# A change to a kernel

A Trainium2 kernel in raw Bass. Each change is traced through the code before it is run; then its result is given, and at the end why.

## The inputs

From the reference program:

~~~python
D_MODEL = 2048
BATCH = 1
SEQ = 256
DEPTH = 2
N_MIXERS = 2
N_HEADS = 16
HEAD_DIM = D_MODEL // N_HEADS
DSA_KV_HEADS = 4
DSA_GROUP = N_HEADS // DSA_KV_HEADS
IDX_HEADS = 16
IDX_DIM = 128
TOPK_MAX = 256
Q_BLOCK = 128
D_FF = 5632
CONV_WIDTH = 3
ROPE_THETA = 10000.0
NORM_EPS = 1e-6
N_A_LAYERS = (DEPTH + 1) // 2
N_B_LAYERS = DEPTH // 2
DSA_Q_COLS = N_HEADS * HEAD_DIM
DSA_KV_COLS = DSA_KV_HEADS * HEAD_DIM
DSA_QI_COLS = IDX_HEADS * IDX_DIM
DSA_KI_COLS = IDX_DIM
DSA_WI_COLS = IDX_HEADS
DSA_IN_COLS = DSA_Q_COLS + 2 * DSA_KV_COLS + DSA_QI_COLS + DSA_KI_COLS + DSA_WI_COLS
kernel_name = "hybrid_stickbreaking_dsa_convffn"
_drawn_inputs = setup_inputs
def setup_inputs(seed: int = 0) -> dict:
    key = jax.random.key(seed)
    ks = jax.random.split(key, 16)
    f32 = jnp.float32
    def nrm(k, shape, fan_in):
        return jax.random.normal(k, shape, f32) * (fan_in ** -0.5)
    def gain(k, shape):
        return 1.0 + 0.02 * jax.random.normal(k, shape, f32)
    return {
        "x": jax.random.normal(ks[0], (BATCH, SEQ, D_MODEL), f32),
        "attn_norm_g": gain(ks[1], (DEPTH, D_MODEL)),
        "ffn_norm_g": gain(ks[2], (DEPTH, D_MODEL)),
        "sb_w_qkv": nrm(ks[3], (N_A_LAYERS, D_MODEL, 3 * N_HEADS * HEAD_DIM), D_MODEL),
        "sb_w_o": nrm(ks[4], (N_A_LAYERS, N_HEADS * HEAD_DIM, D_MODEL), N_HEADS * HEAD_DIM),
        "dsa_w_in": nrm(ks[5], (N_B_LAYERS, D_MODEL, DSA_IN_COLS), D_MODEL),
        "dsa_q_norm_g": gain(ks[6], (N_B_LAYERS, HEAD_DIM)),
        "dsa_k_norm_g": gain(ks[7], (N_B_LAYERS, HEAD_DIM)),
        "dsa_ik_norm_g": gain(ks[8], (N_B_LAYERS, IDX_DIM)),
        "dsa_w_o": nrm(ks[9], (N_B_LAYERS, N_HEADS * HEAD_DIM, D_MODEL), N_HEADS * HEAD_DIM),
        "ffn_w_up": nrm(ks[10], (DEPTH, D_MODEL, 2 * D_FF), D_MODEL),
        "ffn_conv_w": nrm(ks[11], (DEPTH, CONV_WIDTH, 2 * D_FF), CONV_WIDTH),
        "ffn_conv_b": 0.01 * jax.random.normal(ks[12], (DEPTH, 2 * D_FF), f32),
        "ffn_w_down": nrm(ks[13], (DEPTH, D_FF, D_MODEL), D_FF),
    }
def setup_inputs(seed=0):
    import zlib
    import numpy as np
    out = dict(_drawn_inputs(seed))
    spreads = {}
    factors = {'dsa_q_norm_g': 8.0, 'dsa_k_norm_g': 8.0, 'dsa_ik_norm_g': 3.512, 'ffn_conv_b': 3.808}
    for name, (base, spread) in spreads.items():
        noise = np.random.default_rng([zlib.crc32(name.encode()), seed]).standard_normal(out[name].shape)
        drawn = base * np.exp(spread * noise) if base else spread * noise
        out[name] = __import__('jax').numpy.asarray(drawn.astype(out[name].dtype))
    for name, factor in factors.items():
        out[name] = (out[name] * factor).astype(out[name].dtype)
    return out
~~~

## The kernel

This version passes the check below. Parts that the changes do not touch are left out, as marked.

~~~python
from contextlib import ExitStack
import numpy as np
import concourse.bass as bass
from concourse import mybir
F32 = mybir.dt.float32
F32R = mybir.dt.float32r
ALU = mybir.AluOpType
ACT = mybir.ActivationFunctionType
AX = mybir.AxisListType
P = 128
D = 2048
T = 256
KT = D // P
# ... lines 14 to 21 left out
EPS = 1e-6
# ... lines 23 to 28 left out
WO = 4 * 8
# ... lines 30 to 39 left out
BASE_WO = (QKV0, L1_Q + 4 * PAIRS)
NPIECES = BASE_WO[1] + WO + UP + DN
GROUPS = 4 + 2 * UPG + 4
V_GAIN = 0
V_CONV = 4 * KT
V_DSA = V_CONV + 2 * UPG * 32
# ... lines 46 to 51 stand in the diff
            return to.enter_context(nc.sbuf_tensor(name, shape, dt))
        def sem(name):
            return ctx.enter_context(nc.semaphore(name))
        psum = ctx.enter_context(nc.psum_tensor("psum", [P, 8, 512], F32))
# ... lines 56 to 58 left out
        xres = sb("xres", [P, KT, T])
        xg = sb("xg", [P, KT, 2 * T], F32R)
        vecs = sb("vecs", [P, NV + 1])
        avg_d = sb("avg_d", [P, P])
        rs = sb("rs", [P, T + 2])
        part = sb("part", [P, 4, T])
        upad = sb("upad", [P, 4, T + 2])
        conv = sb("conv", [P, 4, T])
        gates = sb("gates", [P, 4, T])
# ... lines 68 to 71 left out
        cst = sb("cst", [P, NC], F32, att_ctx)
        idr = sb("idr", [P, P], F32R, att_ctx)
        with ExitStack() as l0:
            sbm_r = sb("sbm_r", [P, P], F32R, l0)
            rsq = sb("rsq", [P, T], F32, l0)
            tq = sb("tq", [P, 2, T], F32, l0)
            tk = sb("tk", [P, 2, T], F32, l0)
            q0 = sb("q0", [P, 2, T], F32, l0)
            k0 = sb("k0", [P, 2, T], F32, l0)
# ... lines 81 to 93 stand in the diff
        k_all = sb("k_all", [P, KVH, T], F32, l1)
        ki = sb("ki", [P, T], F32, l1)
        tu = sb("tu", [P, 2, T], F32, l1)
# ... lines 97 to 119 left out
        wi_s = sb("wi_s", [P, 2, NH], F32, l1)
        rcs = sb("rcs", [P, 2], F32, l1)
        raw_full = [sem(f"raw_full{s}") for s in range(RING)]
# ... lines 123 to 131 stand in the diff
        ub_copied, up_scaled, tap0, tap1, tap2 = sem("ub_copied"), sem("up_scaled"), sem("tap0"), sem("tap1"), sem("tap2")
        silu_ready, gated, h_hi, h_ready = sem("silu_ready"), sem("gated"), sem("h_hi"), sem("h_ready")
        up_sum = sem("up_sum")
        qb_copied, kb_copied, q_sum, k_sum = sem("qb_copied"), sem("kb_copied"), sem("q_sum"), sem("k_sum")
        q_scaled, k_scaled, q_hi, k_hi = sem("q_scaled"), sem("k_scaled"), sem("q_hi"), sem("k_hi")
        q_ready, k_ready, v_hi, v_ready = sem("q_ready"), sem("k_ready"), sem("v_hi"), sem("v_ready")
        sp_sum, sp_hi, aw_exp, aw_hi = sem("sp_sum"), sem("sp_hi"), sem("aw_exp"), sem("aw_hi")
        z_ready, az_ready, e_ready, l_ready, sp_ready = (sem(n) for n in ("z_ready", "az_ready", "e_ready", "l_ready", "sp_ready"))
        la_ready, a_ready, o_ready = sem("la_ready"), sem("a_ready"), sem("o_ready")
        att_hi, att_ready = sem("att_hi"), sem("att_ready")
        v1_ready, vcur_ready = sem("v1_ready"), sem("vcur_ready")
        tables_ready = sem("tables_ready")
        wi_copied, wi_sum, wi_turned, rcs_s, wis_ready = (sem(n) for n in ("wi_copied", "wi_sum", "wi_turned", "rcs_s", "wis_ready"))
        rb_copied, rb_sum, rb_u, rb_sq = sem("rb_copied"), sem("rb_sum"), sem("rb_u"), sem("rb_sq")
        ms_ready, ln_ready, rsn_ready = sem("ms_ready"), sem("ln_ready"), sem("rsn_ready")
        terms, roped, qr_ready = sem("terms"), sem("roped"), sem("qr_ready")
        lg_ready, rl_ready, sc_half, sc_ready = sem("lg_ready"), sem("rl_ready"), sem("sc_half"), sem("sc_ready")
        topk_s, early_zero = sem("topk_step"), sem("early_zero")
        s_ready, mx_ready, nm_ready, p_ready, rc_ready, pn_ready = (sem(n) for n in ("s_ready", "mx_ready", "nm_ready", "p_ready", "rc_ready", "pn_ready"))
        tr_ready, pt_ready, av_ready = sem("tr_ready"), sem("pt_ready"), sem("av_ready")
        wg = w_all.rearrange("n p k -> p n k")
        tri, neg_one = cst[:, C_TRI:C_TRI + P], cst[:, C_ONE:C_ONE + P]
# ... lines 154 to 161 stand in the diff
            return vecs[:, bass.ds(V_GAIN + m * KT + tile, 1)]
        def times(i, n):
            return 0 if i is None else i * n
        block = ctx.enter_context(nc.Block())
        @block.sync
# ... lines 167 to 172 stand in the diff
                    sp_q.wait_ge(lo_ready, i * RING + s + 1)
                    sp_q.dma_start(raw[:, s, :], wg[:, bass.ds(i * RING + RING + s, 1), :]).then_inc(raw_full[s], 16)
# ... lines 175 to 187 stand in the diff
                if c >= NPIECES:
                    return
                act.wait_ge(raw_full[c % RING], times(i, 16 * per // RING) + 16 * (c // RING + 1))
                if c >= RING or i is not None:
# ... lines 192 to 211 stand in the diff
                    act.wait_ge(x_ready, group)
                act.copy(part[:, :, :], psum[:, bank0:bank0 + 4, T:2 * T]).then_inc(b_copied, 1)
            def out_groups(base, per, m, e0=0, tail=None, head=None):
                for g in range(4):
                    for e in range(e0 if g == 0 else 0, per):
                        if head and g == 0:
                            head(e)
                        split(base + g * per + e + RING)
                        if tail and g == 0:
# ... lines 221 to 235 stand in the diff
                    act.wait_ge(gains_in, 16)
                norm(0, g)
            def l0_ab(j):
# ... lines 239 to 249 stand in the diff
            def l0_pair(j, i, per, first):
                for e in range(12):
                    split((0 if i is not None else 12 * j) + e + RING, i, per)
# ... lines 253 to 259 stand in the diff
                        l0_out(j - 1)
                    if e == 3:
                        act.wait_ge(piece_used, n0 + 4)
                        if not first:
                            act.wait_ge(q_ready, j)
                        act.copy(tq[:, :, :], psum[:, 0:2, T:2 * T]).then_inc(qb_copied, 1)
                    if e == 7:
                        act.wait_ge(piece_used, n0 + 8)
# ... lines 268 to 274 stand in the diff
                                act.wait_ge(z_ready, j)
                            act.copy(dst[:, :, 0, :], src[:, :, :]).then_inc(done, 1)
                    if e == 9:
# ... lines 278 to 293 stand in the diff
                        act.wait_ge(rs_ready, 1)
# ... lines 295 to 305 stand in the diff
            def l0_tail(e):
                if e == 1:
                    l0_ab(PAIRS - 1)
# ... lines 309 to 311 left out
            def conv_scalars(layer, i, val, k, j):
                return vecs[:, bass.ds(V_CONV + layer * UPG * 32 + times(i, 32) + val * 16 + k * 4 + j, 1)]
            def up_slot(layer, i, e, base):
                val = int(e >= 15)
                u = 2 * UPG * layer + 2 * i + val
                f = UPG * layer + i
                if e in (7, 15):
                    act.wait_ge(piece_used, base + 16 * i + e + 1)
                    act.copy(part[:, :, :], psum[:, 4 * val:4 * val + 4, T:2 * T]).then_inc(ub_copied, 1)
                if e in (8, 16):
                    act.wait_ge(up_scaled, u + 1)
                    for k in range(4):
                        last = act.activation(conv[:, k, :], upad[:, k, 0:T], ACT.Identity,
                                              scale=conv_scalars(layer, i, val, k, 0), bias=conv_scalars(layer, i, val, k, 3))
                    last.then_inc(tap0, 1)
                if e == 10:
                    act.wait_ge(tap2, u + 1)
                    act.activation(gates[:, :, :], conv[:, :, :], ACT.Silu).then_inc(silu_ready, 1)
                if e == 19:
                    act.wait_ge(gated, f + 1)
                    act.copy(hid[:, bass.ds(4 * i, 4), 0:T], gates[:, :, :]).then_inc(h_hi, 1)
            def mlp_layer(layer):
                base = BASE_WO[layer] + WO
                m = 1 + 2 * layer
                for e in range(7):
                    split(base + e + RING)
                    if e == 0:
                        norm(m, 3)
# ... lines 340 to 347 stand in the diff
                        up_slot(layer, i, e, base)
                out_groups(base + UP, FT // 2, 2 + 2 * layer, 7)
            mlp_layer(0)
            act.dma_start(cst[:, :], consts_in[:, 0:NC]).then_inc(cst_in, 16)
            def evac_index(B, bank0, last_piece):
                act.wait_ge(piece_used, last_piece + 1)
# ... lines 354 to 356 left out
                act.copy(tu[:, :, TI:T], psum[:, bank0:bank0 + 2, n:2 * n]).then_inc(rb_copied, 1)
            def evac(B, bank0, nh, last_piece, nb):
                act.wait_ge(piece_used, last_piece + 1)
                act.wait_ge(qr_ready, B)
                act.copy(tu[:, 0:nh, :], psum[:, bank0:bank0 + nh, T:2 * T]).then_inc(rb_copied, 1)
                if nb is not None:
                    act.wait_ge(rb_u, nb + 1)
                    act.activation(usq[:, 0:nh, :], tu[:, 0:nh, :], ACT.Square).then_inc(rb_sq, 1)
            def norm_scale(nh, nb):
                act.wait_ge(ms_ready, nb + 1)
                act.activation(rsn[:, 0:nh, :], psum[:, 5, 0:nh * T].rearrange("p (h t) -> p h t", h=nh), ACT.Ln, bias=eps_ap).then_inc(ln_ready, 1)
                act.wait_ge(ln_ready, nb + 1)
                act.activation(rsn[:, 0:nh, :], rsn[:, 0:nh, :], ACT.Exp, scale=-0.5).then_inc(rsn_ready, 1)
# ... lines 370 to 381 left out
            def prt_copy(t):
                act.wait_ge(tr_ready, t + 1)
                act.copy(prt[:, :, :], psum[:, 6:8, 0:384]).then_inc(pt_ready, 1)
            def out_hi(t):
                act.wait_ge(av_ready, t + 1)
                act.copy(att[:, bass.ds(2 * t, 2), 0:T], psum[:, 4, :].rearrange("p (h t) -> p h t", h=2)).then_inc(att_hi, 1)
            def set_v(g):
                act.copy(v_cur[:, :, :], v_all[:, :, bass.ds(g * P, P)]).then_inc(vcur_ready, 1)
            for e in range(4):
                split(L1_QI0 + e + RING)
                if e == 0:
                    norm(2, 3)
                    act.wait_ge(cst_in, 32)
                    act.copy(idr[:, :], ident).then_inc(id_ready, 1)
# ... lines 396 to 403 left out
            act.wait_ge(piece_used, L1_KI + 4)
            act.copy(wi_t[:, :], psum[:, 3, T:2 * T]).then_inc(wi_copied, 1)
# ... lines 406 to 433 left out
            act.wait_ge(piece_used, L1_V + 8)
# ... lines 435 to 463 left out
        def _(dve):
            def split(c, i=None, per=0):
                if c >= NPIECES:
# ... lines 467 to 472 stand in the diff
                    split(g)
                for k in range(4):
# ... lines 475 to 486 stand in the diff
                dve.wait_ge(acc_free, GROUPS * (o // 8) + (4 + 2 * UPG) * (o // 4 % 2) + g + 1)
                dve.tensor_tensor(xres[:, 4 * g:4 * g + 4, :], xres[:, 4 * g:4 * g + 4, :], part[:, :, :], ALU.add).then_inc(x_ready, 1)
            def out_groups(base, per, m, e0=0, tail=None, head=None):
                for g in range(4):
                    for e in range(e0 if g == 0 else 0, per):
                        if head and g == 0:
                            head(e)
                        split(base + g * per + e + RING)
                        if tail and g == 0:
# ... lines 496 to 502 stand in the diff
            def l0_out(j):
                dve.wait_ge(att_hi, j + 1)
                dst = att[:, bass.ds(2 * j, 2), :]
                dve.tensor_tensor(dst[:, :, T:2 * T], psum[:, 7, :].rearrange("p (h t) -> p h t", h=2), f32(dst[:, :, 0:T]),
# ... lines 507 to 520 stand in the diff
                        dve.wait_ge(rsq_ready, 1)
                    if e == 1 and not first:
                        l0_aw_lo(j - 1)
                    if e == 3 and not first:
                        l0_out(j - 1)
                    for at_e, b_done, tmp, summed, scale, dst, done, bank in (
                            (3, qb_copied, tq, q_sum, rsq[:, :], q0, q_scaled, 0), (7, kb_copied, tk, k_sum, rs[:, 0:T], k0, k_scaled, 2)):
# ... lines 528 to 546 stand in the diff
                                                            in1=f32(v_hl[:, st, 0, :]), op0=ALU.mult, op1=ALU.subtract)
                        last.then_inc(v_ready, 1)
            l0_pair(0, None, 0, True)
# ... lines 550 to 557 left out
            def conv_scalars(layer, i, val, k, j):
                return vecs[:, bass.ds(V_CONV + layer * UPG * 32 + times(i, 32) + val * 16 + k * 4 + j, 1)]
            def up_slot(layer, i, e):
                val = int(e >= 15)
                u = 2 * UPG * layer + 2 * i + val
                f = UPG * layer + i
                if e in (7, 15):
                    dve.wait_ge(ub_copied, u + 1)
                    dve.tensor_tensor(part[:, :, :], psum[:, 4 * val:4 * val + 4, 0:T], part[:, :, :], ALU.add).then_inc(acc_free, 1)
                    dve.wait_ge(acc_free, GROUPS * layer + 4 + 2 * i + val + 1)
                    dve.tensor_tensor(upad[:, :, 2:T + 2], part[:, :, :], over_heads(rs[:, 0:T], 4), ALU.mult).then_inc(up_scaled, 1)
                if e in (9, 17):
                    dve.wait_ge(tap0, u + 1)
                    for j, done in ((1, tap1), (2, tap2)):
# ... lines 572 to 574 left out
                        last.then_inc(done, 1)
                        dve.wait_ge(done, u + 1)
                if e == 18:
                    dve.wait_ge(silu_ready, f + 1)
                    dve.tensor_tensor(gates[:, :, :], gates[:, :, :], conv[:, :, :], ALU.mult).then_inc(gated, 1)
                if e == 20:
                    dve.wait_ge(h_hi, f + 1)
                    dst = hid[:, bass.ds(4 * i, 4), :]
                    dve.tensor_tensor(dst[:, :, T:2 * T], gates[:, :, :], f32(dst[:, :, 0:T]), ALU.subtract).then_inc(h_ready, 1)
            def mlp_layer(layer):
                base = BASE_WO[layer] + WO
                m = 1 + 2 * layer
                if layer == 0:
                    dve.wait_ge(pads_zero, 1)
                    dve.wait_ge(vecs_in_s, 16)
                for e in range(7):
# ... lines 591 to 593 left out
                    if e == 4:
                        recip(m)
                        dve.wait_ge(rs_ready, m + 1)
# ... lines 597 to 602 left out
            def evac_index(B, bank0):
                n = T - TI
                dve.wait_ge(rb_copied, B + 1)
                dve.tensor_tensor(tu[:, :, TI:T], psum[:, bank0:bank0 + 2, 0:n], tu[:, :, TI:T], ALU.add).then_inc(rb_sum, 1)
# ... lines 607 to 639 left out
            def rope_prev(B, kind, nb=None, parts=(0, 1)):
                if kind == "ki":
                    rope(B, 1, nb, rope_c[:, 2, :], rope_s[:, 2, :], ki[:, :].unsqueeze(1))
                elif kind == "qi":
                    first = isinstance(B, int) and B == 0
# ... lines 645 to 705 left out
            def out_lo(t):
                dve.wait_ge(att_hi, PAIRS + t + 1)
                dst = att[:, bass.ds(2 * t, 2), :]
# ... lines 709 to 745 left out
            dve.tensor_tensor(wi_t[:, :], psum[:, 3, 0:T], wi_t[:, :], ALU.add).then_inc(wi_sum, 1)
# ... lines 747 to 799 left out
            def l1_tail(e):
                if e in (0, 1):
                    rope_prev(18, "q", 10, (e,))
                if e == 2:
                    out_lo(6)
                if e == 5:
# ... lines 806 to 825 stand in the diff
                n = T - TI
                for ct in range(2):
                    out2 = psum[:, bank0 + ct, 0:2 * n].rearrange("p (a t) -> p a t", a=2)
                    for kk in range(4):
                        w = slice(kk * 256 + ct * P, kk * 256 + (ct + 1) * P)
                        both = xg[:, k0_ + kk, :].rearrange("p (a t) -> p a t", a=2)[:, :, TI:T]
                        mm(out2, w_hi[:, s, w], both, first and kk == 0)
                        last = mm(psum[:, bank0 + ct, 0:n], w_lo[:, s, w], xg[:, k0_ + kk, TI:T])
                last.then_inc(piece_used, 1)
            def proj_tokens(c, i, per, places, kts, k0_, cols, first):
                pe.wait_ge(lo_ready, times(i, per) + c + 1)
                s = c % RING
                for kk in range(kts):
                    w = slice(kk * cols, (kk + 1) * cols)
                    for th in range(2):
                        k = k0_ + kk
                        new = first and kk == 0 and places[th][1]
                        x_hi, x_lo = xg[:, k, th * P:(th + 1) * P], xg[:, k, T + th * P:T + (th + 1) * P]
                        mm(places[th][0], x_hi, w_hi[:, s, w], new)
                        mm(places[th][0], x_hi, w_lo[:, s, w])
# ... lines 846 to 859 stand in the diff
                    n = GROUPS * layer + n0 + g
                    if g >= 2 or n0:
                        pe.wait_ge(acc_free, n - 1)
# ... lines 863 to 869 stand in the diff
                pe.wait_ge(q_ready, j + 1)
                pe.wait_ge(k_ready, j + 1)
# ... lines 872 to 892 stand in the diff
                pe.wait_ge(v_ready, j + 1)
                if not (isinstance(j, int) and j == 0):
# ... lines 895 to 918 stand in the diff
                    if e == 9:
# ... lines 920 to 925 stand in the diff
            def l0_tail(e):
                if e == 1:
                    l0_tri(PAIRS - 1)
                if e == 3:
                    l0_av(PAIRS - 1)
            def wo0_ready(e):
                if e == 0:
                    pe.wait_ge(k_ready, PAIRS)
                pe.wait_ge(att_ready, e + 1)
            out_groups(BASE_WO[0], 0, 8, att, 0, wo0_ready, l0_tail)
            def up_body(layer, i, fi, base, m):
                for e in range(16):
# ... lines 938 to 944 stand in the diff
                    if m is not None and e == 4:
                        pe.wait_ge(acc_free, GROUPS * layer + 4)
                        stat(m, 4)
            def mlp_layer(layer):
                base = BASE_WO[layer] + WO
                up_body(layer, 0, None, base, 1 + 2 * layer)
                with pe.Fori(1, UPG) as i:
                    up_body(layer, i, i, base, None)
                out_groups(base + UP, layer, FT // 2, hid, 4 + 2 * UPG,
                           lambda e: pe.wait_ge(h_ready, UPG * layer + e // 2 + 1))
            mlp_layer(0)
            def mean_squares(nh, nb):
# ... lines 957 to 959 left out
                mm(psum[:, 5, 0:nh * T], avg_h, usq[:, 0:nh, :], True).then_inc(ms_ready, 1)
# ... lines 961 to 994 left out
            def values(t, n_v):
# ... lines 996 to 1000 left out
                mm(o[:, :, P:T], v_cur[:, 1, :], prt[:, :, T:384]).then_inc(av_ready, 1)
            def block1(B, i, per, par, prev_nh, prev_nb, t_log, t_score, g_score, t_tr, n_v, base):
# ... lines 1003 to 1010 left out
                for e in range(4):
                    if index:
                        proj_index(base + e, i, per, 2 * par, 4 * e, e == 0)
                    else:
                        proj(base + e, i, per, 2 * par, xg, 4, 4 * e, 256, e == 0)
# ... lines 1016 to 1021 left out
                    if e == 3:
                        if t_log is not None:
                            logits(t_log)
                        if t_tr is not None:
                            values(t_tr, n_v)
                        if t_score is not None:
# ... lines 1028 to 1034 stand in the diff
                if e == 0:
                    pe.wait_ge(acc_free, GROUPS)
                    stat(2, 4)
# ... lines 1038 to 1091 left out
def kernel(x, attn_norm_g, ffn_norm_g, sb_w_qkv, sb_w_o, dsa_w_in, dsa_q_norm_g, dsa_k_norm_g, dsa_ik_norm_g, dsa_w_o,
# ... lines 1093 to 1102 left out
    q, k, v, qi, kk, wi = np.split(win, np.cumsum([D, kv, kv, D, P]), axis=1)
# ... lines 1104 to 1118 left out
    vecs = np.concatenate(gains + [taps, np.stack(dsa, axis=1), np.full((P, 1), EPS, np.float32)], axis=1)
# ... lines 1120 to 1133 left out
~~~

## The check

Each version is built for the chip and then run in the instruction-level simulator with its race detector on. The run must end, and the outputs must be finite and agree with the reference within bounds. A version can fail by a data race, a semaphore race, a deadlock, NaN or inf, wrong values, a read of memory that it has not written, or a refusal by the build. The simulator fills memory that was never written with NaN and refuses most reads of bytes that still belong to an earlier tile.

## Change 1, to the kernel above

~~~diff
--- before.py
+++ after.py
@@ -46,6 +46,8 @@
 NV = V_DSA + 3
 C_TRI, C_ONE, C_AVG, C_ID, C_SBM, C_CM, C_COS, C_SIN = 0, 128, 256, 384, 512, 640, 1024, 1280
 NC = 1536
+ZN = 2 * (T + P)
+Z1 = 2 * T
 def build(nc, x_in, w_all, vecs_in, consts_in, out):
     with ExitStack() as ctx:
         def sb(name, shape, dt=F32, to=ctx):
@@ -81,13 +83,13 @@
             q_hl = sb("q_hl", [P, 2, 2, T], F32R, l0)
             k_hl = sb("k_hl", [P, 2, 2, T], F32R, l0)
             v_hl = sb("v_hl", [P, 2, 2, T], F32R, l0)
-            sp_hl = sb("sp_hl", [P, 2, 2, 384], F32R, l0)
-            aw_hl = sb("aw_hl", [P, 2, 2, 384], F32R, l0)
+            sp_hl = sb("sp_hl", [P, 2, ZN], F32R, l0)
+            aw_hl = sb("aw_hl", [P, 2, ZN], F32R, l0)
             tri_r = sb("tri_r", [P, P], F32R, l0)
             neg_r = sb("neg_r", [P, P], F32R, l0)
-            az = sb("az", [P, 2, 384], F32, l0)
-            sp = sb("sp", [P, 2, 384], F32, l0)
-            aw = sb("aw", [P, 2, 384], F32, l0)
+            az = sb("az", [P, ZN], F32, l0)
+            sp = sb("sp", [P, ZN], F32, l0)
+            aw = sb("aw", [P, ZN], F32, l0)
         l1 = att_ctx
         v_all = sb("v_all", [P, 2, 512], F32, l1)
         v_cur = sb("v_cur", [P, 2, P], F32, l1)
@@ -123,9 +125,10 @@
         hi_ready, lo_ready, piece_used = sem("hi_ready"), sem("lo_ready"), sem("piece_used")
         gains_in, vecs_in_s, avg_in, cst_in = sem("gains_loaded"), sem("vecs_loaded"), sem("avg_loaded"), sem("cst_loaded")
         x_loaded = [sem(f"x_loaded{g}") for g in range(4)]
-        stored, pads_zero, ones_set = sem("stored"), sem("pads_zero"), sem("ones_set")
+        stored, pads_zero, ones_set, warm_set = sem("stored"), sem("pads_zero"), sem("ones_set"), sem("warm_set")
+        xg_tile, col_done, tail_sum, tail_ready = sem("xg_tile"), sem("col_done"), sem("tail_sum"), sem("tail_ready")
         acc_free, b_copied = sem("acc_free"), sem("b_copied")
-        x_ready, sq_ready, sqsum_ready = sem("x_ready"), sem("sq_ready"), sem("sqsum_ready")
+        x_ready, sq_ready, sqsum_ready, fold_ready = sem("x_ready"), sem("sq_ready"), sem("sqsum_ready"), sem("fold_ready")
         xhi_ready, xg_ready = sem("xhi_ready"), sem("xg_ready")
         stat_ready, root_ready, rs_ready = sem("stat_ready"), sem("root_ready"), sem("rs_ready")
         rsq_ready, id_ready = sem("rsq_ready"), sem("id_ready")
@@ -154,8 +157,10 @@
         avg_h, ident = cst[:, C_AVG:C_AVG + P], cst[:, C_ID:C_ID + P]
         cmask = cst[:, C_CM:C_CM + 384]
         cos_t, sin_t = cst[:, C_COS:C_COS + T], cst[:, C_SIN:C_SIN + T]
+        z_all = psum[:, 5:7, :].rearrange("p b c -> p (b c)")[:, 0:ZN]
         THREE = ((0, 0), (0, 1), (1, 0))
         at, width = (0, 128), (128, 256)
+        early_sq = gates[:, :, :], conv[:, :, :], part[:, :, :], upad[:, :, 2:T + 2]
         def f32(ap):
             return ap.bitcast(F32)
         def gain(m, tile):
@@ -167,6 +172,8 @@
         def _(sp_q):
             for n in range(RING):
                 sp_q.dma_start(raw[:, n, :], wg[:, n, :]).then_inc(raw_full[n], 16)
+                sp_q.dma_start(xres[:, 4 * n:4 * n + 4, :], x_in[:, 4 * n:4 * n + 4, :]).then_inc(x_loaded[n], 16)
+            sp_q.dma_start(avg_d[:, :], consts_in[:, NC:NC + P]).then_inc(avg_in, 16)
             loops = (NPIECES - RING) // RING
             with sp_q.Fori(0, loops) as i:
                 for s in range(RING):
@@ -175,13 +182,17 @@
             for n in range(RING * (loops + 1), NPIECES):
                 sp_q.wait_ge(lo_ready, n - RING + 1)
                 sp_q.dma_start(raw[:, n % RING, :], wg[:, n, :]).then_inc(raw_full[n % RING], 16)
+            for ct in range(4):
+                sp_q.wait_ge(tail_ready, ct + 1)
+                sp_q.dma_start(out[:, 12 + ct, :], xres[:, 12 + ct, :]).then_inc(stored, 16)
+            sp_q.wait_ge(stored, 112)
         @block.gpsimd
         def _(pool):
+            pool.memset(part[:, 0:2, :], 0.0).then_inc(warm_set, 1)
             pool.memset(upad[:, :, 0:2], 0.0).then_inc(pads_zero, 1)
-            for g in range(4):
+            for g in range(3):
                 pool.wait_ge(x_ready, 12 + g + 1)
                 pool.dma_start(out[:, 4 * g:4 * g + 4, :], xres[:, 4 * g:4 * g + 4, :]).then_inc(stored, 16)
-            pool.wait_ge(stored, 64)
         @block.scalar
         def _(act):
             def split(c, i=None, per=0):
@@ -192,20 +203,21 @@
                     act.wait_ge(piece_used, times(i, per) + c - RING + 1)
                 act.copy(w_hi[:, c % RING, :], raw[:, c % RING, :]).then_inc(hi_ready, 1)
             def norm(m, g):
-                n = 4 * m + g
                 if m == 0:
                     split(g)
                     act.wait_ge(x_loaded[g], 16)
                 else:
-                    act.wait_ge(x_ready, n - 4 + 1)
+                    act.wait_ge(x_ready, 4 * (m - 1) + g + 1)
                 for k in range(4):
                     act.activation(xg[:, 4 * g + k, 0:T], xres[:, 4 * g + k, :], ACT.Copy, scale=gain(m, 4 * g + k)).then_inc(xhi_ready, 1)
-                if not (m == 0 and g == 0):
-                    act.wait_ge(sqsum_ready, n)
-                act.activation(conv[:, :, :], xres[:, 4 * g:4 * g + 4, :], ACT.Square).then_inc(sq_ready, 1)
+                if m:
+                    if g > 1:
+                        act.wait_ge(sqsum_ready, 3 * m + g - 1)
+                    act.activation(conv[:, :, :] if g else gates[:, :, :], xres[:, 4 * g:4 * g + 4, :], ACT.Square).then_inc(sq_ready, 1)
             def root(m, bank):
                 act.wait_ge(stat_ready, m + 1)
-                act.activation(rs[:, :], psum[:, bank, 0:T + 2], ACT.Sqrt, bias=eps_ap).then_inc(root_ready, 1)
+                n = T + 2 if m % 2 == 0 else T
+                act.activation(rs[:, 0:n], psum[:, bank, 0:n], ACT.Sqrt, bias=eps_ap).then_inc(root_ready, 1)
             def copy_b(group, bank0, last_piece):
                 act.wait_ge(piece_used, last_piece + 1)
                 if group:
@@ -221,15 +233,10 @@
                             tail(e)
                         if g and e == 0 and m < 4:
                             norm(m, g - 1)
-                    copy_b(4 * (m - 1) + g, 4 * (g % 2), base + g * per + per - 1)
+                    if m < 4 or g < 3:
+                        copy_b(4 * (m - 1) + g, 4 * (g % 2), base + g * per + per - 1)
             eps_ap = vecs[:, NV:NV + 1]
             act.dma_start(vecs[:, 0:V_CONV], vecs_in[:, 0:V_CONV]).then_inc(gains_in, 16)
-            act.dma_start(xres[:, 0:4, :], x_in[:, 0:4, :]).then_inc(x_loaded[0], 16)
-            for g in range(1, 4):
-                act.dma_start(xres[:, 4 * g:4 * g + 4, :], x_in[:, 4 * g:4 * g + 4, :]).then_inc(x_loaded[g], 16)
-            act.dma_start(avg_d[:, :], consts_in[:, NC:NC + P]).then_inc(avg_in, 16)
-            act.dma_start(vecs[:, V_CONV:], vecs_in[:, V_CONV:]).then_inc(vecs_in_s, 16)
-            act.dma_start(cst[:, :], consts_in[:, 0:NC]).then_inc(cst_in, 16)
             act.preload_act_table_set("natural_log_exp_and_others")
             for g in range(4):
                 if g == 0:
@@ -239,11 +246,11 @@
                 act.wait_ge(la_ready, j + 1)
                 if not isinstance(j, int) or j > 0:
                     act.wait_ge(a_ready, j)
-                act.activation(aw[:, :, :], psum[:, 5:7, 0:384], ACT.Exp).then_inc(aw_exp, 1)
+                act.activation(aw[:, :], z_all, ACT.Exp).then_inc(aw_exp, 1)
                 act.wait_ge(aw_exp, j + 1)
                 if not isinstance(j, int) or j > 0:
                     act.wait_ge(o_ready, j)
-                act.copy(aw_hl[:, :, 0, :], aw[:, :, :]).then_inc(aw_hi, 1)
+                act.copy(aw_hl[:, 0, :], aw[:, :]).then_inc(aw_hi, 1)
             def l0_out(j):
                 act.wait_ge(o_ready, j + 1)
                 act.copy(att[:, bass.ds(2 * j, 2), 0:T], psum[:, 7, :].rearrange("p (h t) -> p h t", h=2)).then_inc(att_hi, 1)
@@ -253,7 +260,20 @@
                     n0 = 12 * j
                     if e == 1 and not first:
                         l0_ab(j - 1)
-                    if e == 2 and first:
+                    if e == 0 and first:
+                        act.dma_start(cst[:, :], consts_in[:, 0:NC]).then_inc(cst_in, 16)
+                        act.dma_start(vecs[:, V_CONV:], vecs_in[:, V_CONV:]).then_inc(vecs_in_s, 16)
+                    if e < 2 and first:
+                        for g in (2 * e, 2 * e + 1):
+                            act.activation(early_sq[g], xres[:, 4 * g:4 * g + 4, :], ACT.Square).then_inc(sq_ready, 1)
+                    if e == 4 and first:
+                        act.wait_ge(cst_in, 16)
+                        act.copy(idr[:, :], ident)
+                        act.copy(tri_r[:, :], tri)
+                        act.copy(neg_r[:, :], neg_one)
+                        act.copy(sbm_r[:, :], cst[:, C_SBM:C_SBM + P]).then_inc(id_ready, 1)
+                    if e == 6 and first:
+                        act.wait_ge(vecs_in_s, 16)
                         root(0, 7)
                         act.preload_act_table_set("natural_log_exp_and_others")
                     if e == 3 and not first:
@@ -268,7 +288,7 @@
                         if not first:
                             act.wait_ge(k_ready, j)
                         act.copy(tk[:, :, :], psum[:, 2:4, T:2 * T]).then_inc(kb_copied, 1)
-                    for at_e, scaled, src, dst, done in ((4, q_scaled, q0, q_hl, q_hi), (8, k_scaled, k0, k_hl, k_hi)):
+                    for at_e, scaled, src, dst, done in ((7 if first else 4, q_scaled, q0, q_hl, q_hi), (8, k_scaled, k0, k_hl, k_hi)):
                         if e == at_e:
                             act.wait_ge(scaled, j + 1)
                             if not first:
@@ -278,16 +298,16 @@
                         act.wait_ge(z_ready, j + 1)
                         if not first:
                             act.wait_ge(sp_sum, j)
-                        act.activation(az[:, :, :], psum[:, 5:7, 0:384], ACT.Abs).then_inc(az_ready, 1)
+                        act.activation(az[:, :], z_all, ACT.Abs).then_inc(az_ready, 1)
                         act.wait_ge(az_ready, j + 1)
-                        act.activation(az[:, :, :], az[:, :, :], ACT.Exp, scale=-1.0).then_inc(e_ready, 1)
+                        act.activation(az[:, :], az[:, :], ACT.Exp, scale=-1.0).then_inc(e_ready, 1)
                         act.wait_ge(e_ready, j + 1)
-                        act.activation(az[:, :, :], az[:, :, :], ACT.Ln, bias=1.0).then_inc(l_ready, 1)
+                        act.activation(az[:, :], az[:, :], ACT.Ln, bias=1.0).then_inc(l_ready, 1)
                     if e == 11:
                         act.wait_ge(sp_sum, j + 1)
                         if not first:
                             act.wait_ge(la_ready, j)
-                        act.copy(sp_hl[:, :, 0, :], sp[:, :, :]).then_inc(sp_hi, 1)
+                        act.copy(sp_hl[:, 0, :], sp[:, :]).then_inc(sp_hi, 1)
                         act.wait_ge(piece_used, n0 + 12)
                         if not first:
                             act.wait_ge(o_ready, j)
@@ -295,11 +315,6 @@
                         for st in range(2):
                             last = act.activation(v_hl[:, st, 0, :], psum[:, 4, st * T:(st + 1) * T], ACT.Copy, scale=rs[:, T + st:T + st + 1])
                         last.then_inc(v_hi, 1)
-            act.wait_ge(cst_in, 16)
-            act.copy(idr[:, :], ident)
-            act.copy(tri_r[:, :], tri)
-            act.copy(neg_r[:, :], neg_one)
-            act.copy(sbm_r[:, :], cst[:, C_SBM:C_SBM + P]).then_inc(id_ready, 1)
             l0_pair(0, None, 0, True)
             with act.Fori(1, PAIRS) as i:
                 l0_pair(i, i, 12, False)
@@ -340,8 +355,6 @@
                     if e == 4:
                         root(m, 4)
                         act.preload_act_table_set("silu_and_others")
-                if layer == 0:
-                    act.wait_ge(vecs_in_s, 16)
                 with act.Fori(0, UPG) as i:
                     for e in range(7, 23):
                         split(base + e + RING, i, 16)
@@ -467,6 +480,11 @@
                     return
                 dve.wait_ge(hi_ready, times(i, per) + c + 1)
                 dve.tensor_tensor(w_lo[:, c % RING, :], raw[:, c % RING, :], f32(w_hi[:, c % RING, :]), ALU.subtract).then_inc(lo_ready, 1)
+            def fold(m):
+                dve.wait_ge(sqsum_ready, 3 * m + 3)
+                dve.tensor_tensor(gates[:, 0:2, :], gates[:, 0:2, :], gates[:, 2:4, :], ALU.add).then_inc(fold_ready, 1)
+                dve.wait_ge(fold_ready, 2 * m + 1)
+                dve.tensor_tensor(gates[:, 0, :], gates[:, 0, :], gates[:, 1, :], ALU.add).then_inc(fold_ready, 1)
             def norm(m, g):
                 n = 4 * m + g
                 if m == 0:
@@ -475,12 +493,26 @@
                     dve.wait_ge(xhi_ready, 4 * n + k + 1)
                     last = dve.scalar_tensor_tensor(out=xg[:, 4 * g + k, T:2 * T], in0=xres[:, 4 * g + k, :], scalar=gain(m, 4 * g + k),
                                                     in1=f32(xg[:, 4 * g + k, 0:T]), op0=ALU.mult, op1=ALU.subtract)
-                last.then_inc(xg_ready, 1)
-                dve.wait_ge(sq_ready, n + 1)
-                dve.tensor_reduce(gates[:, g, :], conv[:, :, :].rearrange("p k t -> p t k"), AX.X, ALU.add).then_inc(sqsum_ready, 1)
+                    if n == 0:
+                        last.then_inc(xg_tile, 1)
+                if n:
+                    last.then_inc(xg_ready, 1)
+                if m and g:
+                    dve.wait_ge(sq_ready, n + 1)
+                    if g > 1:
+                        dve.wait_ge(sqsum_ready, 3 * m + g - 1)
+                    dve.tensor_tensor(gates[:, :, :], gates[:, :, :], conv[:, :, :], ALU.add).then_inc(sqsum_ready, 1)
+                if m and g == 3:
+                    fold(m)
+            def early_sums(g):
+                dve.wait_ge(sq_ready, g + 1)
+                if g > 1:
+                    dve.wait_ge(sqsum_ready, g - 1)
+                dve.tensor_tensor(gates[:, :, :], gates[:, :, :], early_sq[g], ALU.add).then_inc(sqsum_ready, 1)
             def recip(m):
+                n = T + 2 if m % 2 == 0 else T
                 dve.wait_ge(root_ready, m + 1)
-                dve.reciprocal(rs[:, :], rs[:, :]).then_inc(rs_ready, 1)
+                dve.reciprocal(rs[:, 0:n], rs[:, 0:n]).then_inc(rs_ready, 1)
             def add_group(o, g, bank0):
                 dve.wait_ge(b_copied, o + 1)
                 dve.tensor_tensor(part[:, :, :], psum[:, bank0:bank0 + 4, 0:T], part[:, :, :], ALU.add).then_inc(acc_free, 1)
@@ -496,7 +528,14 @@
                             tail(e)
                         if g and e == 1 and m < 4:
                             norm(m, g - 1)
-                    add_group(4 * (m - 1) + g, g, 4 * (g % 2))
+                    if m < 4 or g < 3:
+                        add_group(4 * (m - 1) + g, g, 4 * (g % 2))
+            def add_last():
+                for ct in range(4):
+                    dve.wait_ge(col_done, ct + 1)
+                    dve.tensor_tensor(part[:, ct, :], psum[:, 4 + ct, 0:T], xres[:, 12 + ct, :], ALU.add).then_inc(tail_sum, 1)
+                    dve.wait_ge(tail_sum, ct + 1)
+                    dve.tensor_tensor(xres[:, 12 + ct, :], psum[:, 4 + ct, T:2 * T], part[:, ct, :], ALU.add).then_inc(tail_ready, 1)
             dve.wait_ge(gains_in, 16)
             for g in range(4):
                 norm(0, g)
@@ -507,14 +546,19 @@
                                   ALU.subtract).then_inc(att_ready, 1)
             def l0_aw_lo(j):
                 dve.wait_ge(aw_hi, j + 1)
-                dve.tensor_tensor(aw_hl[:, :, 1, :], aw[:, :, :], f32(aw_hl[:, :, 0, :]), ALU.subtract).then_inc(a_ready, 1)
+                dve.tensor_tensor(aw_hl[:, 1, :], aw[:, :], f32(aw_hl[:, 0, :]), ALU.subtract).then_inc(a_ready, 1)
             def over_heads(ap, n=2):
                 return ap.unsqueeze(1).to_broadcast([P, n, T])
             def l0_pair(j, i, per, first):
                 n0 = None if i is not None else 12 * j
                 for e in range(12):
                     split((0 if i is not None else 12 * j) + e + RING, i, per)
-                    if e == 2 and first:
+                    if e in (1, 2) and first:
+                        early_sums(e)
+                    if e == 3 and first:
+                        early_sums(3)
+                        fold(0)
+                    if e == 6 and first:
                         recip(0)
                         dve.wait_ge(rs_ready, 1)
                         dve.tensor_scalar(rsq[:, :], rs[:, 0:T], ATT_SCALE, None, ALU.mult).then_inc(rsq_ready, 1)
@@ -528,19 +572,20 @@
                         if e == at_e:
                             dve.wait_ge(b_done, j + 1)
                             dve.tensor_tensor(tmp[:, :, :], psum[:, bank:bank + 2, 0:T], tmp[:, :, :], ALU.add).then_inc(summed, 1)
+                        if e == (6 if first and at_e == 3 else at_e):
                             dve.wait_ge(summed, j + 1)
                             dve.tensor_tensor(dst[:, :, :], tmp[:, :, :], over_heads(scale), ALU.mult).then_inc(done, 1)
-                    for at_e, hi, src, dst, done in ((5, q_hi, q0, q_hl, q_ready), (8, k_hi, k0, k_hl, k_ready)):
+                    for at_e, hi, src, dst, done in ((7 if first else 5, q_hi, q0, q_hl, q_ready), (8, k_hi, k0, k_hl, k_ready)):
                         if e == at_e:
                             dve.wait_ge(hi, j + 1)
                             dve.tensor_tensor(dst[:, :, 1, :], src[:, :, :], f32(dst[:, :, 0, :]), ALU.subtract).then_inc(done, 1)
                     if e == 10:
                         dve.wait_ge(l_ready, j + 1)
-                        dve.scalar_tensor_tensor(out=sp[:, :, :], in0=psum[:, 5:7, 0:384], scalar=0.0, in1=az[:, :, :],
+                        dve.scalar_tensor_tensor(out=sp[:, :], in0=z_all, scalar=0.0, in1=az[:, :],
                                                  op0=ALU.max, op1=ALU.add).then_inc(sp_sum, 1)
                     if e == 11:
                         dve.wait_ge(sp_hi, j + 1)
-                        dve.tensor_tensor(sp_hl[:, :, 1, :], sp[:, :, :], f32(sp_hl[:, :, 0, :]), ALU.subtract).then_inc(sp_ready, 1)
+                        dve.tensor_tensor(sp_hl[:, 1, :], sp[:, :], f32(sp_hl[:, 0, :]), ALU.subtract).then_inc(sp_ready, 1)
                         dve.wait_ge(v_hi, j + 1)
                         for st in range(2):
                             last = dve.scalar_tensor_tensor(out=v_hl[:, st, 1, :], in0=psum[:, 4, st * T:(st + 1) * T], scalar=rs[:, T + st:T + st + 1],
@@ -806,20 +851,26 @@
                     out_lo(7)
             out_groups(BASE_WO[1], 8, 3, 0, l1_tail, l1_head)
             mlp_layer(1)
+            add_last()
         @block.tensor
         def _(pe):
             def mm(o, lhsT, rhs, start=False):
                 return pe.matmul(o, lhsT, rhs, start=start, stop=True, skip_group_check=True)
-            def proj(c, i, per, bank0, act_in, kts, k0_, cols, first):
+            def proj(c, i, per, bank0, act_in, kts, k0_, cols, first, by_tile=False, by_col=False):
                 pe.wait_ge(lo_ready, times(i, per) + c + 1)
                 s = c % RING
                 for ct in range(cols // P):
                     for kk in range(kts):
                         w = slice(kk * cols + ct * P, kk * cols + (ct + 1) * P)
                         k = k0_ + kk
+                        if by_tile and ct == 0:
+                            pe.wait_ge(xg_tile, kk + 1)
                         mm(psum[:, bank0 + ct, :], w_hi[:, s, w], act_in[:, k, :], first and kk == 0)
                         last = mm(psum[:, bank0 + ct, 0:T], w_lo[:, s, w], act_in[:, k, 0:T])
-                last.then_inc(piece_used, 1)
+                    if by_col:
+                        last.then_inc(col_done, 1)
+                if not by_col:
+                    last.then_inc(piece_used, 1)
             def proj_index(c, i, per, bank0, k0_, first):
                 pe.wait_ge(lo_ready, times(i, per) + c + 1)
                 s = c % RING
@@ -846,14 +897,13 @@
                         last = mm(places[th][0], x_lo, w_hi[:, s, w])
                 last.then_inc(piece_used, 1)
             def stat(m, bank):
-                pe.wait_ge(sqsum_ready, 4 * (m + 1))
+                pe.wait_ge(fold_ready, 2 * (m + 1))
                 if m == 0:
                     pe.wait_ge(avg_in, 16)
-                for g in range(4):
-                    mm(psum[:, bank, 0:T], avg_d[:, :], gates[:, g, :], g == 0)
-                for th in range(2):
-                    for g in range(4):
-                        last = mm(psum[:, bank, T + th:T + th + 1], gates[:, g, th * P:(th + 1) * P], avg_d[:, 0:1])
+                last = mm(psum[:, bank, 0:T], avg_d[:, :], gates[:, 0, :], True)
+                if m % 2 == 0:
+                    for th in range(2):
+                        last = mm(psum[:, bank, T + th:T + th + 1], gates[:, 0, th * P:(th + 1) * P], avg_d[:, 0:1])
                 last.then_inc(stat_ready, 1)
             def out_groups(base, layer, per, src, n0, ready, tail=None):
                 for g in range(4):
@@ -863,7 +913,8 @@
                     for e in range(per):
                         if g == 0:
                             ready(e)
-                        proj(base + g * per + e, None, 0, 4 * (g % 2), src, 2, 2 * e, 512, e == 0)
+                        final = layer and n0 and g == 3 and e == per - 1
+                        proj(base + g * per + e, None, 0, 4 * (g % 2), src, 2, 2 * e, 512, e == 0, by_col=final)
                         if tail and g == 0:
                             tail(e)
             def l0_logits(j):
@@ -872,21 +923,20 @@
                 if not (isinstance(j, int) and j == 0):
                     pe.wait_ge(a_ready, j)
                 for h in range(2):
-                    b = 5 + h
                     for n, (kp, qp) in enumerate(THREE):
-                        mm(psum[:, b, 0:T], k_hl[:, h, kp, 0:P], q_hl[:, h, qp, :], n == 0)
-                        mm(psum[:, b, T:384], k_hl[:, h, kp, P:T], q_hl[:, h, qp, P:T])
-                    mm(psum[:, b, 0:P], idr[:, :], sbm_r[:, :])
-                    last = mm(psum[:, b, T:384], idr[:, :], sbm_r[:, :])
-                last.then_inc(z_ready, 1)
+                        new = h == 0 and n == 0
+                        mm(psum[:, 5, h * T:(h + 1) * T], k_hl[:, h, kp, 0:P], q_hl[:, h, qp, :], new)
+                        mm(psum[:, 6, h * P:(h + 1) * P], k_hl[:, h, kp, P:T], q_hl[:, h, qp, P:T], new)
+                mask = sbm_r[:, :].unsqueeze(1).to_broadcast([P, 2, P])
+                mm(psum[:, 5, :].rearrange("p (h t) -> p h t", h=2)[:, :, 0:P], idr[:, :], mask)
+                mm(psum[:, 6, 0:T].rearrange("p (h t) -> p h t", h=2), idr[:, :], mask).then_inc(z_ready, 1)
             def l0_tri(j):
                 pe.wait_ge(sp_ready, j + 1)
-                for h in range(2):
-                    b = 5 + h
-                    for part_ in range(2):
-                        mm(psum[:, b, 0:T], tri_r[:, :], sp_hl[:, h, part_, 0:T])
-                        mm(psum[:, b, P:T], neg_r[:, :], sp_hl[:, h, part_, T:384])
-                        last = mm(psum[:, b, T:384], tri_r[:, :], sp_hl[:, h, part_, T:384])
+                late = psum[:, 5, :].rearrange("p (h t) -> p h t", h=2)[:, :, P:T]
+                for part_ in range(2):
+                    mm(psum[:, 5, :], tri_r[:, :], sp_hl[:, part_, 0:Z1])
+                    mm(late, neg_r[:, :], sp_hl[:, part_, Z1:ZN].rearrange("p (h t) -> p h t", h=2))
+                    last = mm(psum[:, 6, 0:T], tri_r[:, :], sp_hl[:, part_, Z1:ZN])
                 last.then_inc(la_ready, 1)
             def l0_av(j):
                 pe.wait_ge(a_ready, j + 1)
@@ -895,24 +945,25 @@
                     pe.wait_ge(att_ready, j)
                 for h in range(2):
                     for n, (vp, ap) in enumerate(THREE):
-                        mm(psum[:, 7, h * T:(h + 1) * T], v_hl[:, 0, vp, h * P:(h + 1) * P], aw_hl[:, h, ap, 0:T], h == 0 and n == 0)
-                        last = mm(psum[:, 7, h * T + P:(h + 1) * T], v_hl[:, 1, vp, h * P:(h + 1) * P], aw_hl[:, h, ap, T:384])
+                        mm(psum[:, 7, h * T:(h + 1) * T], v_hl[:, 0, vp, h * P:(h + 1) * P], aw_hl[:, ap, h * T:(h + 1) * T], h == 0 and n == 0)
+                        last = mm(psum[:, 7, h * T + P:(h + 1) * T], v_hl[:, 1, vp, h * P:(h + 1) * P],
+                                  aw_hl[:, ap, Z1 + h * P:Z1 + (h + 1) * P])
                 last.then_inc(o_ready, 1)
             def l0_pair(j, i, per, first):
                 c0 = 0 if i is not None else 12 * j
                 for e in range(12):
                     kind, q = e // 4, e % 4
-                    if first and kind == 0:
-                        pe.wait_ge(xg_ready, q + 1)
+                    if first and kind == 0 and q:
+                        pe.wait_ge(xg_ready, q)
                     if q == 0 and not first:
                         pe.wait_ge((q_ready, k_ready, v_ready)[kind], j)
                     if kind < 2:
-                        proj(c0 + e, i, per, 2 * kind, xg, 4, 4 * q, 256, q == 0)
+                        proj(c0 + e, i, per, 2 * kind, xg, 4, 4 * q, 256, q == 0, by_tile=first and e == 0)
                     else:
                         proj_tokens(c0 + e, i, per, ((psum[:, 4, 0:T], True), (psum[:, 4, T:2 * T], False)), 4, 4 * q, 256, q == 0)
                     if e == 1 and not first:
                         l0_tri(j - 1)
-                    if e == 2 and first:
+                    if e == 6 and first:
                         stat(0, 7)
                     if e == 3 and not first:
                         l0_av(j - 1)
@@ -920,6 +971,9 @@
                         if first:
                             pe.wait_ge(id_ready, 1)
                         l0_logits(j)
+            pe.wait_ge(warm_set, 1)
+            for n in range(7):
+                mm(psum[:, 7, 0:T], part[:, 0, 0:P], part[:, 1, :], True)
             l0_pair(0, None, 0, True)
             with pe.Fori(1, PAIRS) as i:
                 l0_pair(i, i, 12, False)
@@ -938,7 +992,7 @@
                     if e % 8 == 0:
                         pe.wait_ge(acc_free, GROUPS * layer + 3 + 2 * i + e // 8)
                     if m is not None and e < 8 and e % 2 == 0:
-                        pe.wait_ge(xg_ready, 4 * m + e // 2 + 1)
+                        pe.wait_ge(xg_ready, 4 * m + e // 2)
                     if m is not None and e == 8:
                         pe.wait_ge(root_ready, m + 1)
                     proj(base + e, fi, 16, 4 * (e // 8), xg, 2, 2 * (e % 8), 512, e % 8 == 0)
@@ -1028,7 +1082,7 @@
                             scores(t_score, g_score)
             pe.wait_ge(acc_free, GROUPS - 1)
             for e in range(4):
-                pe.wait_ge(xg_ready, 8 + e + 1)
+                pe.wait_ge(xg_ready, 8 + e)
                 proj_index(L1_QI0 + e, None, 0, 0, 4 * e, e == 0)
             for e in range(4):
                 proj(L1_KI + e, None, 0, 2 + e // 2, xg, 8, 8 * (e % 2), P, e % 2 == 0)
~~~

### Trace

1. Hunks in order.
 - Constants `ZN`=768, `Z1`=512.
 - `sp_hl`, `aw_hl`, `az`, `sp`, `aw` flattened: [head, 384] becomes [early 2×256 | late 2×128].
 - New semaphores `warm_set`, `xg_tile`, `col_done`, `tail_sum`, `tail_ready`, `fold_ready`.
 - `z_all` over banks 5 and 6; `early_sq` over gates, conv, part, upad.
 - SP queue: x and avg loads, four tail stores, wait 112. Pool: memset of `part[:, 0:2]`, three stores.
 - ACT: norm squares, root width, the last copy_b dropped, DMAs and constant copies moved into the first pair.
 - DVE: fold, early_sums, recip, add_last.
 - PE: by_tile, by_col, stat, logits, tri, av, warm-up, xg_ready counts.

2. Space. Each buffer keeps 768 fp32 per plane (2×384), so there is no growth. `psum[:, 5:7, :]` flattened and cut to 768 covers bank 5 whole and bank 6 columns 0:256, contiguous per partition.

3. SP queue. `for n in range(RING)` indexes `x_loaded[n]`, which has four entries. RING is set in an omitted line; pieces 0..3 are pre-split by `norm(0, g)` with `split(g)`, then pairs use `+ RING`, so RING is 4. Every x group is loaded. `cst_in` previously reached 16 from the startup load and 32 from the reload after `mlp_layer(0)`; it still does. The first load now sits at e==0 of the first pair.

4. Warm-up. Pool memsets `part[:, 0:2, :]`, and PE waits `warm_set` 1. Seven matmuls read fp32 `part` and write bank 7. Does anything overwrite `part` while they read? `early_sq[2]` is `part`, written by ACT at e==1 of pair 0. ACT before that does `split(e + RING)`, e=1 being piece 5, which needs `piece_used` >= 2. That is incremented by PE's last matmul of piece 1, after the warm-up; the Trainium skill states matmuls complete in program order. Closed, and through the same chain ACT's write follows the Pool memset.

5. `early_sq[3]` is `upad[:, :, 2:T+2]`, written at e==1. Pool memsets columns 0:2 only; disjoint. `upad` is first used by `up_slot` far later. `early_sq[0]`=gates and [1]=conv are written at e==0. ACT counts `sq_ready` 1..4 for layer 0. With m=1, g=0 gives 5, so DVE's `sq_ready >= n+1` with n=5 asks 6: both squares are in. Consistent.

6. `early_sums`: g=1 at e==1 waits sq 2, adds conv, sum 1. g=2 waits sq 3 and sum 1. g=3 waits sq 4 and sum 2; sum 3. `fold(0)` waits sum 3, then fold 1, then 2. Does any waiting cycle arise? At e=2 DVE needs sq 3, set by ACT at e=1 after `split(5)`; PE piece 1 needs lo_ready of piece 1 and `xg_ready` 1, which DVE's norm gives before pair 0. No cycle. `part` as the third square is read at e==2; its next writer is a later copy_b behind PE waits. `conv` is next written by norm(1, g≥1).

7. norm for m≥1. g=0 writes gates; g=1 writes conv; g=2 waits `sqsum >= 3m+1`, g=3 waits `3m+2`. DVE: g=1 adds, 3m+1; g=2 waits 3m+1, 3m+2; g=3 waits 3m+2, 3m+3. For g=0 the overwritten gates must have finished prior reading: stat(0) by PE before root, and in layer 0 MLP `gates` used by `gated`/`h_ready`. ACT norm(2,0) occurs in the `out_groups` after MLP; `x_ready` 5 follows DVE's group add, which DVE issues after its h_lo, and piece use by PE that waited h_ready. For m=1, `x_ready >= 1` follows PE's Wo pieces, after stat(0). For m=3, norm(2)'s stat precedes; norm(3,0) comes after `x_ready` 9 from Wo of layer 1. For conv at g=1, prior readers are ordered alike. Closed.

8. Final group: norm(m, 3) on ACT at e==0 of the next section, `x_ready >= 4(m-1)+4`. DVE increments it in `add_group` for m<4. Good.

9. `xg_ready` now omits n==0: totals become n for group n. PE waits: pair 0 `q` for q≥1 → group q done count q. MLP: `4*m + e//2`: group n=4m+e/2 done count n. Layer-1 index: `8+e`. Consistent. Piece 0 uses `xg_tile >= kk+1`, kk 0..3, for ct 0; each DVE tile increment covers its lo half, and its own wait covers the hi half.

10. First pair timing. PE stat(0,7) is at e==6, after proj 6; bank 7 was last touched by the warm-up, same engine. It waits `fold_ready` 2, set by DVE at e==3, and `avg_in`. ACT root at e==6 waits `stat_ready`: ACT at that point has split piece 10, which needed `piece_used` 7 (piece 6 used). PE at stat depends on DVE e=3: DVE e=3 waits `qb_copied`, which ACT gives at e==3. Fine. DVE at e==6: split(10), then recip waits root, then q scaling: `summed` 1, `rs`. The loop at e==6 with at_e=3: the first `if e == at_e` ran at e=3; scaling runs at e=6 after rsq. At e==7 DVE k: waits `kb_copied`; ACT at e==7 waits `piece_used >= 8`, PE piece 7 needs lo_ready 8, given earlier. ACT q_hi at e==7 after kb copy waits `q_scaled`; DVE at e==6 gives it before. DVE order at e==7: split, k sum, k scale, then q_lo with `q_hi`. ACT does kb_copy, then q_hi. ACT at e==8: k_hi waits k_scaled, given by DVE at e==7. No cycle.
 `rsq` was computed with a wait on `rs_ready` but is it visible when q0 scaling reads it on DVE? A same-engine RAW needs a semaphore, the Trainium skill says. The line left out at 519–520 region shows context `dve.wait_ge(rsq_ready, 1)` directly after. Closed.

11. `vecs_in_s`: the second vecs DMA moved; `root` uses `eps_ap = vecs[:, NV]`, in that DMA; ACT waits `vecs_in_s` 16 before root. DVE's wait remains in mlp. ACT's own tap use follows its e==6 wait. `id_ready` 1 comes at e==4 from the last of four copies; the ACT queue is strict FIFO, but does its completion imply the earlier ones'? The removed block had the same four copies in the same order, and strict FIFO is stated. PE reads at e==9.
 The startup `cst` DMA writes before att_ctx consumers only; its first reader waits `cst_in` 16.

12. Root widths. m even: T+2; m odd: T. stat matches. Odd m: `rs[:, T:T+2]` unused in the MLP, and layer-1 values use m=2. Stat columns T+th in the same bank: start=True on 0:T clears the bank's bits, so first writes at T, T+1 overwrite. Good.

13. l0_logits. h=0 n=0 starts banks 5 and 6. h=1 without start: bits clear in columns 256:512, so overwrite; bank 6 likewise at 128:256. Masks: bank 5 [:, :, 0:128] for both heads, 2×128 moving by broadcast; sbm_r broadcast stride 0 as a moving operand is 3-D; dtypes both F32R. z_ready on the last matmul.
 tri: bank 5 512 columns, `late` columns 128:256 of each head from Z1:ZN as [2,128]; bank 6 from Z1:ZN. Old code matches per head. av: `aw_hl[:, ap, h*T:(h+1)*T]` 256 and late slice 128. Correct.
 Bank 6's columns 256:512 are never read via z_all (ends at 768). Collisions: ACT Abs waits z_ready, DVE waits l_ready, tri waits sp_ready. Exp waits la_ready; next logits wait `a_ready` j, which follows aw_exp.

14. Tail. Final: layer=1, n0 nonzero, g=3, e=10·2+1=21: by_col, so four `col_done`, no `piece_used`. `final = layer and n0 and ...`; Wo of layer 1 has n0=0. Loss of the last `piece_used`: consumers are splits beyond NPIECES (none) and copy_b (dropped). Bank 4+ct per column: bank 4..7. DVE reads bank 4+ct after column ct's last matmul, PE then writes bank 5+ct: distinct. `part[:, ct]` was last read by DVE's group-2 `xres` add, which waited `acc_free`; add_last's write waits `col_done`, which PE gives after waiting for the last piece's `lo_ready`, and DVE raises that after the add. The `tail_sum` write/read is waited. Each `tensor_tensor` has one PSUM input.
 Is there a hazard between Pool's `out[:, 8:12]` store and the tail? Disjoint tiles. `x_ready` 13..15 come from g 0..2. stored: 3×16 + 4×16 = 112. `stored` is shared by Pool and SP DMAs, but the only wait is on the full total, so no partial count can satisfy it.

15. acc_free counts. The final group's two increments vanish; its last waiters: `acc_free, n-1` with n = GROUPS+...+g; g=3 waits for group 1's. add_group's wait uses totals through g=2. Fine.

16. Race on `xres` early: ACT Square at e<2 reads `xres[4g]`, each waited in norm(0, g). The riskiest change is `early_sq` reusing `part` and `upad`; line `act.wait_ge(piece_used, times(i, per) + c - RING + 1)` closes it. One more check: first upad scaling by DVE follows DVE's own early_sums read. The forecast is a pass; residual risk lies in omitted lines such as DVE's mlp and the stride-0 mask operand.

Verdict before the run: it passes the check (chance of passing: 77 in 100).

### Result

The version failed with a semaphore race.

~~~text
SemaphoreRace: SP (I-109) increments semaphore 115:stored from 48 to 64 and is not ordered after Pool (I-11102)'s wait for it >= 48, which can be met by Pool (I-122) (incremented it to 16), Pool (I-124) (incremented it to 32), Pool (I-126) (incremented it to 48) and also by Pool (I-124) (incremented it to 32), Pool (I-126) (incremented it to 48) and this update: on hardware the wait may pass after either.
~~~

## Trying a fix

The message pits SP's store I-109, which raises `stored` from 48 to 64, against a Pool wait for 48 on that semaphore. Pool's three stores I-122, I-124 and I-126 supply 3 × 16 = 48. Change 1 removed Pool's printed wait for 64, so I-11102 is likely a closing wait that the build adds for Pool's own DMAs. Change 1 also put four SP increments of 16 on `stored`; one can replace a missing part of Pool's 48, and nothing orders it after that wait or the counted increments. Step 14 considered only the wait for 112. A repair can give each issuing queue its own completion count. SP's loads already have theirs, so only the tail stores need a new semaphore, and each engine can wait for its own total: 48 and 64.

~~~diff
--- before.py
+++ after.py
@@ -127,4 +127,5 @@
         x_loaded = [sem(f"x_loaded{g}") for g in range(4)]
         stored, pads_zero, ones_set, warm_set = sem("stored"), sem("pads_zero"), sem("ones_set"), sem("warm_set")
+        tail_stored = sem("tail_stored")
         xg_tile, col_done, tail_sum, tail_ready = sem("xg_tile"), sem("col_done"), sem("tail_sum"), sem("tail_ready")
         acc_free, b_copied = sem("acc_free"), sem("b_copied")
@@ -185,6 +186,6 @@
             for ct in range(4):
                 sp_q.wait_ge(tail_ready, ct + 1)
-                sp_q.dma_start(out[:, 12 + ct, :], xres[:, 12 + ct, :]).then_inc(stored, 16)
-            sp_q.wait_ge(stored, 112)
+                sp_q.dma_start(out[:, 12 + ct, :], xres[:, 12 + ct, :]).then_inc(tail_stored, 16)
+            sp_q.wait_ge(tail_stored, 64)
         @block.gpsimd
         def _(pool):
@@ -194,4 +195,5 @@
                 pool.wait_ge(x_ready, 12 + g + 1)
                 pool.dma_start(out[:, 4 * g:4 * g + 4, :], xres[:, 4 * g:4 * g + 4, :]).then_inc(stored, 16)
+            pool.wait_ge(stored, 48)
         @block.scalar
         def _(act):
~~~

After the patch only Pool raises `stored`, to exactly 48, and only SP raises `tail_stored`, to exactly 64. Neither wait can be met by a foreign or later increment, and every store is still awaited. The patch costs one semaphore, which should fit, and no memory. The reported increment belongs to the tail, so most of the run was probably already clean; what remains is a wrong value or a fault hidden behind this one. Chance of passing: 88 in 100.

The patched version passed the check.

The run confirms that with `tail_stored` for SP and `stored` for Pool the race is gone and the outputs agree; the patched version was not run on a chip. The patch cures the fault and gives up no overlap or part of the change. That the build adds the wait I-11102 remains a guess, and no run tested `pool.wait_ge(stored, 48)` alone. The printed code shows no other place to mend.

## Why change 1 failed

An increment that a wait for at least a count did not count is safe when it is ordered after the wait or after the increments that the wait counted. SP's tail stores have neither order: SP waits only for `tail_ready` before them. This is a settled rule of the check, and the message applies it.

Before the change, Pool made all four stores and waited for `stored` at 64, the full sum, so no other increment could stand in for a missing one.

On a chip the wait can pass early: the Trainium skill's DMA page reports that for two DMAs sharing a semaphore. Still, `sp_q.wait_ge(stored, 112)` holds SP until all seven stores land. What follows I-11102 is not printed, so harm is unsettled (not run).

The trace in hindsight. Step 14 went wrong: "the only wait is on the full total, so no partial count can satisfy it". Its sum of 112 is right, and it names the sharing of `stored` by Pool and SP. It then took the printed wait for the only one.

The diff showed the exposure: `pool.wait_ge(stored, 64)` disappears, Pool is left with no printed wait for its own stores, and SP adds to Pool's semaphore. Asking what a wait for Pool's own total would mean exposes the mix of both queues' increments. The wait itself appears only in the message.

Step 15 also miscounts: "The final group's two increments vanish". The dropped `add_group` gives `acc_free` one increment and `x_ready` one. Its conclusion about the remaining waiters does not depend on that.

To carry over. When a change adds increments to a semaphore that another queue already uses, check for every wait for at least a count that each increment it did not count is ordered after that wait or after the increments that it counted. Otherwise a mix of both can meet it; a final wait for the grand total does not rule that out.
